# A change to a kernel

A Trainium2 kernel in raw Bass. Each change is traced through the code before it is run; then its result is given, and at the end why.

## The inputs

From the reference program:

~~~python
D_MODEL = 1024
BATCH = 1
SEQ = 512
DEPTH = 2
CHUNK = 64
N_META = 16
Q_BLOCK = 128
ROPE_THETA = 500000.0
NORM_EPS = 1e-6
POOL_WINDOWS = (2, 4, 8, 16)
POOL_GROUP = D_MODEL // 8
POOL_WIDTH = POOL_GROUP * len(POOL_WINDOWS)
DA_HEADS = 4
DA_DIM = 64
DA_VDIM = 2 * DA_DIM
DA_QK = DA_HEADS * 2 * DA_DIM
DA_WIDTH = DA_HEADS * DA_VDIM
DA_ROPE = DA_DIM // 4
DA_SUBLN_EPS = 1e-5
RW_HEAD = 64
RW_WIDTH = D_MODEL // 2
RW_HEADS = RW_WIDTH // RW_HEAD
RW_DECAY_LORA = 64
RW_A_LORA = 64
RW_GATE_LORA = 128
RW_SHIFT_WIDTH = 3 * RW_WIDTH + RW_DECAY_LORA + RW_A_LORA + RW_GATE_LORA
RW_SPLITS = (RW_WIDTH, 2 * RW_WIDTH, 3 * RW_WIDTH, 3 * RW_WIDTH + RW_DECAY_LORA,
             3 * RW_WIDTH + RW_DECAY_LORA + RW_A_LORA)
RW_GN_EPS = 64e-5
N_BRANCH = 3
BRANCH_WIDTH = 512
IN_PARTS = (POOL_WIDTH, DA_QK, DA_QK, DA_WIDTH, RW_SHIFT_WIDTH, N_BRANCH * D_MODEL)
IN_WIDTH = sum(IN_PARTS)
IN_SPLITS = tuple(int(s) for s in np.cumsum(IN_PARTS)[:-1])
D_FF = 2816
def setup_inputs(seed=0):
    out = dict(first_inputs(seed))
    for name, value in second_inputs(seed + 1).items():
        if name != "x":
            out[name + "_2"] = value
    return out
def setup_inputs(seed=0):
    import zlib
    import numpy as np
    out = dict(_drawn_inputs(seed))
    spreads = {}
    factors = {}
    for name, (base, spread) in spreads.items():
        noise = np.random.default_rng([zlib.crc32(name.encode()), seed]).standard_normal(out[name].shape)
        drawn = base * np.exp(spread * noise) if base else spread * noise
        out[name] = jnp.asarray(drawn.astype(out[name].dtype))
    for name, factor in factors.items():
        out[name] = (out[name] * factor).astype(out[name].dtype)
    return out
~~~

## The kernel

This version passes the check below. Parts that the changes do not touch are left out, as marked.

~~~python
import math
import numpy as np
import concourse.bass as bass
from concourse import mybir
from contextlib import ExitStack
F32 = mybir.dt.float32
F32R = mybir.dt.float32r
I32 = mybir.dt.int32
ALU = mybir.AluOpType
ACT = mybir.ActivationFunctionType
AX = mybir.AxisListType
MUL, ADD, SUB, MAX, MIN = ALU.mult, ALU.add, ALU.subtract, ALU.max, ALU.min
# ... lines 13 to 15 left out
FIRST = (0, 12)
ALPHA = 2.0 ** 0.25
BRANCHES = (1, 2, 0)
NFF = 22
# ... lines 20 to 25 stand in the diff
        nonlocal n
        at[name] = n
        n += w
    for l in range(2):
        for name, w in (("norm_mix", 8), ("norm_ffn", 8), ("pool_scale", 4), ("da_subln", 1), ("rw_mu", 14),
                        ("rw_w0", 4), ("rw_a0", 4), ("rw_k_k", 4), ("rw_k_a", 4), ("rw_r_k", 4),
                        ("rw_lnx_w", 4), ("rw_lnx_b", 4), ("ffn_conv", 132), ("da_lambda", 4)):
            add((name, l), w)
    for name, w in (("norm_final", 8), ("c_2", 8), ("ada_b_2", 48), ("b_in_2", 24), ("hgrn_lb_2", 4),
                    ("hgrn_norm_w_2", 1), ("conv_w_2", 124), ("conv_b_2", 4), ("conv_ln_g_2", 4),
                    ("conv_ln_b_2", 4), ("b_out_2", 8), ("ln1_g_2", 8), ("ln1_b_2", 8), ("ln2_g_2", 8),
                    ("ln2_b_2", 8), ("router_bias_2", 16), ("router_w_2", 128), ("route", 308)):
        add(name, w)
    return at, n
def const_plan():
    at, n = {}, 0
    for name, w in (("id", 128), ("one", 128), ("blk", 128), ("mA", 64), ("mAT", 64), ("mO", 64),
                    ("mUs", 64), ("mUi", 64), ("id64", 64), ("rot", 128), ("cos", T), ("sin", T), ("am", 64),
                    ("ic", 64), ("rs", T)):
# ... lines 45 to 51 stand in the diff
    return at, n
def consts(block):
    at, n = const_plan()
    c = np.zeros((128, n), np.float32)
    def put(name, a):
        o, w = at[name]
        c[:, o:o + w] = a
    p = np.arange(128)[:, None]
    q = np.arange(128)[None, :]
# ... lines 61 to 87 left out
    for g, w in enumerate((2, 4, 8, 16)):
        ic[g] = np.float32(1) / np.minimum(np.arange(1, 17), w).astype(np.float32)
    put("ic", ic.reshape(1, 64))
    t = np.arange(T)
    put("rs", np.where((t == 0) | ((t >= 16) & ((t - 16) % 64 == 0)), 0.0, 1.0)[None, :])
    if block == 0:
        return c
    t = np.arange(512)
    put("hrs", np.where(t % 128 == 0, 0.0, 1.0)[None, :])
# ... lines 97 to 105 stand in the diff
    def done(self, key):
        self.n += self.step
        assert self.at.setdefault(key, self.n) == self.n, key
        return self.sem, self.step
    def __getitem__(self, key):
        return self.sem, self.at[key] if self.known else self.at.get(key, 1)
class Awaits:
    def __init__(self, e, seen=()):
        self.e, self.seen = e, dict(seen)
    def wait_ge(self, sem, value):
        if self.seen.get(sem.name, 0) < value:
            self.seen[sem.name] = value
            self.e.wait_ge(sem, value)
class Counting:
    def op(self, *a, **k):
        return self
    wait_ge = then_inc = matmul = transpose = dma_start = indirect_dma_start = op
    tensor_tensor = tensor_scalar = scalar_tensor_tensor = copy_predicated = tensor_copy = tensor_reduce = op
    tensor_tensor_scan = preload_act_table_set = memset = reciprocal = activation = copy = sem_inc = op
    def value_load(self, *a, **k):
        return 0
# ... lines 127 to 131 left out
class Banks:
    def __init__(self, signals):
        self.s, self.at = signals, {}
# ... lines 135 to 137 left out
    def place(self, w, key, n=1, first=0):
        if not first <= self.next <= self.lim - n:
            self.next = first
        b = self.next
        self.next += n
        assert self.at.setdefault(key, b) == b, key
        self.await_empty(w, b, n)
        return b
    def even(self):
        self.next += self.next % 2
# ... lines 148 to 157 left out
        self.rows, self.index, self.n = [], {}, 0
# ... lines 159 to 182 left out
class Kernel:
    kept = (T, 512)
    def c(self, name):
        o, w = self.cat[name]
        return self.K[:, o:o + w]
# ... lines 188 to 190 left out
    def colr(self, name, a, b, l=None):
        o = self.cols_at[name if l is None else (name, l)]
        return self.COLS[:, o + a:o + b]
# ... lines 194 to 210 left out
def high_parts(k, e, w, upto):
    while k.hi_at < min(upto, len(k.slabs.rows)):
        i = k.hi_at
        k.hi_at += 1
        if k.slabs.rows[i][1]:
            n, hs = k.slabs.size(i), k.slabs.rows[i][4]
            w.wait_ge(*k.s[f"w{i % NRING}"][i])
            last = k.slabs.before(i)
# ... lines 219 to 244 left out
def project_beside(k, e, w, slabs, rhs, made, at, n=T, cut=False):
# ... lines 246 to 292 left out
def power_act(k, e, w, name, key, out, src, scale, eps, n=T):
# ... lines 294 to 296 left out
    e.activation(k.tv(out, n), src, ACT.Ln, scale=scale, bias=k.eps[eps]).then_inc(*s.done(key + ("log",)))
    w.wait_ge(*s[key + ("log",)])
    e.activation(out, out, ACT.Exp, scale=-0.5).then_inc(*s.done(key + ("rstd",)))
# ... lines 300 to 346 left out
def rms_dve(k, e, w, st, rs, high, key):
    s = k.s
    def scaled(q, name, cols):
# ... lines 350 to 358 left out
def scaled_result_dve(k, e, w, dst, b, made, done, n=T):
# ... lines 360 to 431 left out
def fill_act(k, e, w, l, at):
    s, f = k.s, k.fill[l]
    slabs, events = f.log[at]
    while k.fill_at["act"] < events:
# ... lines 436 to 456 left out
        else:
            w.wait_ge(*s["pool_pe"][l, i, "out", hi])
            w.wait_ge(*s["pool_dve"][l, i, "pooled"])
            e.activation(k.UU[i][:, 16 + a:16 + a + ln], k.PS[:, 6 + hi, 0:ln], ACT.Copy,
                         scale=k.col("pool_scale", i, l)).then_inc(*s["pool_act"].done((l, i, "out", hi)))
# ... lines 462 to 489 left out
def inputs_pe(k, e, w, l):
    s, banks = k.s, k.banks
    P, A, V = s["lin_pe"], s["lin_act"], s["lin_dve"]
# ... lines 493 to 517 left out
    first, st = slab(0), ("mix", l)
# ... lines 519 to 526 left out
    two = project_beside(k, e, w, slabs, k.hx, lambda q: s["part_dve"][l, "h", q], two_at, cut=True)
# ... lines 528 to 545 left out
    s, at = k.s, k.banks.at
    P, A, V = s["lin_pe"], s["lin_act"], s["lin_dve"]
# ... lines 548 to 589 left out
    s, at = k.s, k.banks.at
    P, A, V = s["lin_pe"], s["lin_act"], s["lin_dve"]
# ... lines 592 to 680 left out
def along(k, e, j, b, left, right, of, to, at=0):
    ck, cw = chunks(j)
    two = right.shape[-1] == 128
# ... lines 684 to 691 left out
def core_pe(k, e, w, l, fill):
    s, banks = k.s, k.banks
    P, V, A = s["core_pe"], s["core_dve"], s["core_act"]
# ... lines 695 to 697 left out
    for j, (t0, n) in enumerate(TILES):
# ... lines 699 to 785 left out
        last = "R"
        if j:
# ... lines 788 to 800 left out
            last = "XX"
# ... lines 802 to 815 left out
        for q in range(4):
            u = lambda part: lambda rows, g: U[rows, 4 * g + q, 64 * part:64 * part + 64]
            pq = lambda kind: lambda rows, g: k.bPQ[rows, 8 * g + 4 * kind + q, 0:cw]
            tok = lambda x: lambda rows, g: x[rows, q, 64 * g:64 * g + 64]
# ... lines 820 to 854 left out
    n, (ck, cw), at = TILES[j][1], chunks(j), k.banks.at
# ... lines 856 to 863 left out
    s, at = k.s, k.banks.at
    P, V, A = s["core_pe"], s["core_dve"], s["core_act"]
# ... lines 866 to 915 left out
    s, at = k.s, k.banks.at
    P, V, A = s["core_pe"], s["core_dve"], s["core_act"]
# ... lines 918 to 1037 left out
    s, at = k.s, k.banks.at
# ... lines 1039 to 1043 left out
        e.scalar_tensor_tensor(out=k.tv(k.T1[:, n]), in0=k.pv(at[l, "sum", n]), scalar=-1.0 / 64,
                               in1=k.tv(k.AH[:, n]), op0=MUL, op1=ADD).then_inc(*post.done((l, "centre", n)))
# ... lines 1046 to 1067 left out
    s, banks = k.s, k.banks
    P, V, A = s["att_pe"], s["att_dve"], s["att_act"]
# ... lines 1070 to 1154 left out
def attention_act(k, e, w, l, fill):
    s, at = k.s, k.banks.at
    P, V, A = s["att_pe"], s["att_dve"], s["att_act"]
# ... lines 1158 to 1182 left out
    def soft(u):
# ... lines 1184 to 1193 left out
        for c in range(2):
# ... lines 1195 to 1198 left out
            ins = e.activation(dst, src, ACT.Exp, bias=sc[0:n, 6 + c:7 + c], scale=0.125,
                               accum_out=sc[0:n, 8 + c:9 + c])
# ... lines 1201 to 1231 left out
    s, at = k.s, k.banks.at
    P, V, A, G = s["att_pe"], s["att_dve"], s["att_act"], s["att_pool"]
# ... lines 1234 to 1278 left out
        step = lambda name: V.done((l, name, u))
# ... lines 1280 to 1357 left out
def merge_pe(k, e, w, l):
    s, banks = k.s, k.banks
# ... lines 1360 to 1372 left out
    first = [slab(0), slab(1)]
    at = [banks.place(w, ("out", l, m), 2) for m in range(2)]
    two = project_beside(k, e, w, first, rhs, lambda q: s["part_dve"][l, "merged", q], at, T - t0)
# ... lines 1376 to 1413 left out
def merge_dve(k, e, w, l):
    s, at = k.s, k.banks.at
    own, n_own = slice(FIRST[l], T), T - FIRST[l]
# ... lines 1417 to 1465 left out
    s, banks = k.s, k.banks
# ... lines 1467 to 1473 left out
    s, at = k.s, k.banks.at
# ... lines 1475 to 1502 left out
    s, banks = k.s, k.banks
# ... lines 1504 to 1556 left out
def ffn_act(k, e, w, l):
    s, at = k.s, k.banks.at
    A = s["ffn_act"]
    own = slice(T - k.kept[l], T)
# ... lines 1561 to 1616 left out
def ffn_dve(k, e, w, l):
    s, at = k.s, k.banks.at
    V = s["ffn_dve"]
    n = k.kept[l]
    own = slice(T - n, T)
# ... lines 1622 to 1692 left out
def ffn_pool(k, e, w, l):
# ... lines 1694 to 1696 left out
    for f in range(NFF - 1):
        w.wait_ge(*s["ffn_act"][l, "silu", f])
        w.wait_ge(*s["ffn_dve"][l, "tap", f, 1, 0])
        own = slice(T - k.kept[l], T)
# ... lines 1701 to 1703 left out
    V = k.s["final_dve"]
# ... lines 1705 to 1727 left out
    A, V = k.s["final_act"], k.s["final_dve"]
# ... lines 1729 to 1755 left out
    s, banks, one = k.s, k.banks, k.c("one")
    P, V, A = s["final_pe"], s["final_dve"], s["final_act"]
# ... lines 1758 to 1781 left out
    s, at = k.s, k.banks.at
    P, V, A = s["final_pe"], s["final_dve"], s["final_act"]
# ... lines 1784 to 1800 left out
    e.activation(k.fstd, k.fstd, ACT.Exp, scale=-0.5).then_inc(*A.done("columns"))
def final_dve(k, e, w):
    s, at = k.s, k.banks.at
    P, V, A = s["final_pe"], s["final_dve"], s["final_act"]
# ... lines 1805 to 1814 left out
    def scaled(q):
# ... lines 1816 to 1818 left out
        e.scalar_tensor_tensor(out=k.UU2[:, q], in0=k.UU2[:, q], scalar=k.MOD[:, 8 + q:9 + q], in1=k.RS, op0=MUL,
                               op1=MUL).then_inc(*V.done(("scaled", q)))
# ... lines 1821 to 1836 left out
    e.tensor_scalar(k.fscale, k.fstd, ALPHA, None, MUL)
    e.scalar_tensor_tensor(out=k.fshift, in0=k.PS[:, at["final columns"], 0:4], scalar=ALPHA, in1=k.fstd, op0=MUL,
                           op1=MUL).then_inc(*V.done("columns"))
def zero_results(k, e, w):
    s, zt = k.s, k.zt
    w.wait_ge(*s["gate_out0"][0, 22])
# ... lines 1843 to 1849 stand in the diff
    squares_pe(k, e, w, st, tmp, nt, first)
def sums_pe(k, e, w, st, src, nt, made, first=0):
    s, banks = k.s, k.banks
    b = banks.place(w, (st, "sum"), 1, first)
# ... lines 1854 to 1856 left out
    ins.then_inc(*s["ln_pe"].done((st, "sum")))
    banks.emptied_by(b, 1, "ln_dve", (st, "centre", nt - 1))
def squares_pe(k, e, w, st, tmp, nt, first=0):
    s, banks = k.s, k.banks
# ... lines 1861 to 1865 left out
def ln_act(k, e, w, st, dst, tmp, rs, nt, width, scale, shift, func=ACT.Identity, after=None):
    s = k.s
    table_act(k, e)
    for q in range(nt):
        if q >= 2:
            w.wait_ge(*s["ln_pe"][st, q - 2])
        w.wait_ge(*s["ln_dve"][st, "centre", q])
# ... lines 1873 to 1876 left out
    for q in range(nt):
        w.wait_ge(*s["ln_dve"][st, "scaled", q])
        e.activation(dst(q), dst(q), func, scale=scale(q), bias=shift(q)).then_inc(*s["ln_act"].done((st, q)))
# ... lines 1880 to 1883 left out
def ln_dve(k, e, w, st, src, dst, rs, nt, width, after=None):
    s, at = k.s, k.banks.at
    V = s["ln_dve"]
    w.wait_ge(*s["ln_pe"][st, "sum"])
    for q in range(nt):
        e.scalar_tensor_tensor(out=dst(q), in0=k.PS[:, at[st, "sum"], 0:512], scalar=-1.0 / width, in1=src(q), op0=MUL,
                               op1=ADD).then_inc(*V.done((st, "centre", q)))
# ... lines 1891 to 1893 left out
        e.tensor_tensor(dst(q), dst(q), rs, MUL).then_inc(*V.done((st, "scaled", q)))
# ... lines 1895 to 1900 left out
    A = k.s["ln_act"]
# ... lines 1902 to 1911 left out
    V = k.s["ln_dve"]
# ... lines 1913 to 1915 left out
        e.tensor_tensor(a[0], a[0], a[1], ADD).then_inc(*V.done((st, "sum", i)))
        w.wait_ge(*V[st, "sum", i])
    e.tensor_scalar(k.stat(st, "mean", i), a[0], -1.0 / 1024, None, MUL).then_inc(*V.done((st, "mean", i)))
def rows_dve(k, e, w, st, i, src, tmp, dst, gain, shift, total=None):
    V = k.s["ln_dve"]
# ... lines 1921 to 1927 left out
    e.scalar_tensor_tensor(out=dst, in0=tmp, scalar=k.stat(st, "dev", i), in1=shift, op0=MUL, op1=ADD,
                           accum_out=total).then_inc(*V.done((st, "out", i)))
ORDER = [16, 20, 17, 21, 18, 22, 19, 23, 4, 5, 6, 7, 0, 1, 2, 3, 12, 13, 14, 15, 8, 9, 10, 11]
# ... lines 1931 to 1934 left out
def mixer_pe(k, e, w):
    s, banks = k.s, k.banks
# ... lines 1937 to 1944 left out
    two = dict(zip(ORDER, project_beside(k, e, w, slabs, rhs, lambda q: s["part_dve"]["u", q], two_at, 512)))
# ... lines 1946 to 1954 left out
    P, V, A = s["hgrn_pe"], s["hgrn_dve"], s["hgrn_act"]
# ... lines 1956 to 2028 left out
    banks.next = 4
# ... lines 2030 to 2039 left out
    s, banks = k.s, k.banks
# ... lines 2041 to 2087 left out
    s, at = k.s, k.banks.at
    A, V, P = s["hgrn_act"], s["hgrn_dve"], s["hgrn_pe"]
# ... lines 2090 to 2142 left out
        at = 4 + 2 * (lev % 2)
# ... lines 2144 to 2210 left out
def mixer_dve(k, e, w):
    s, at = k.s, k.banks.at
    A, V, P, C = s["hgrn_act"], s["hgrn_dve"], s["hgrn_pe"], s["conv_dve"]
# ... lines 2214 to 2227 left out
    taps, ready, last = [0] * 4, 0, 0
    def conv(n):
        nonlocal last
        for _ in range(n):
# ... lines 2232 to 2244 left out
            last = q
# ... lines 2246 to 2302 left out
                e.tensor_tensor_scan(k.Bm[:, h], k.c("hrs"), k.SF[:, h], 0.0, MUL, ADD).then_inc(*V.done(("gate", h)))
# ... lines 2304 to 2367 left out
    def own(i):
# ... lines 2369 to 2393 left out
    O = s["out2_dve"]
    def add(half, i):
        cols = slice(512 * half, 512 * half + 512)
        t, z = k.half[i % 2], k.z[i][:, cols]
        w.wait_ge(*s["out2_pe"]["z", half, i])
        if half or i >= 2:
            w.wait_ge(*(O["z", half, i - 2] if i >= 2 else O["z", 0, 2 + i]))
        e.tensor_tensor(t, k.PS[:, 4 * half + i, :], k.row["g1"][:, cols], MUL).then_inc(*O.done(("z", half, i, "scaled")))
        w.wait_ge(*O["z", half, i, "scaled"])
        w.wait_ge(*s["row_dve"]["x", i])
        e.scalar_tensor_tensor(out=z, in0=t, scalar=k.fshift[:, i:i + 1], in1=z, op0=ADD, op1=ADD,
                               accum_out=k.stat("ln1", ("first", "second")[half], i)).then_inc(*O.done(("z", half, i)))
# ... lines 2406 to 2449 left out
class Chain:
    def __init__(self, w, signal, stage):
        self.w, self.steps, self.stage, self.n = w, signal, stage, 0
    def after(self):
        if self.n:
            self.w.wait_ge(*self.steps[self.stage, self.n])
        self.n += 1
        return self.steps.done((self.stage, self.n))
    def on(self):
        self.n += 1
        return self.steps.done((self.stage, self.n))
    def ends(self):
        return self.stage, self.n
# ... lines 2463 to 2466 left out
    s, banks = k.s, k.banks
# ... lines 2468 to 2528 left out
def routing_dve(k, e, w):
    s = k.s
    R = k.R
    sg, sb, sel, cmb, slot = R[0], R[1], R[5], R[6], R[7]
    four, diag, tril, group, token, starts, places, names, home, beyond = [
# ... lines 2534 to 2536 left out
    own = lambda x: q2(x).unsqueeze(3).broadcast_to([128, 16, 4, 4])
# ... lines 2538 to 2540 left out
    step = Chain(w, D, "route")
# ... lines 2542 to 2568 left out
    step = Chain(w, D, "weight")
# ... lines 2570 to 2586 left out
    step = Chain(w, D, "slot")
    blocks, ci, first = k.r16[3:6]
# ... lines 2589 to 2606 left out
    step = Chain(w, D, "index")
# ... lines 2608 to 2617 left out
    e.tensor_tensor(k.hot, k.SL0[:, 0:4].unsqueeze(2).broadcast_to([128, 4, 128]),
                    places.unsqueeze(1).broadcast_to([128, 4, 128]), ALU.is_equal).then_inc(*t)
    w.wait_ge(*D[step.ends()])
    for i in range(4):
        e.scalar_tensor_tensor(out=k.hot[:, i], in0=places, scalar=k.SL0[:, 4 + i:5 + i], in1=k.hot[:, i],
                               op0=ALU.is_equal, op1=ADD).then_inc(*D.done("first slots" if i == 3 else ("first slots", i)))
    t = step.on()
    e.tensor_tensor(k.past, wide(k.SL, NB + 1), starts.unsqueeze(1).broadcast_to([128, 8, NB + 1]), ALU.is_ge).then_inc(*t)
    t = step.after()
    e.tensor_reduce(k.nth, k.past, AX.X, ADD).then_inc(*t)
    e.tensor_tensor(k.within, k.past[:, :, 0:NB], k.past[:, :, 1:NB + 1], SUB).then_inc(*step.on())
    t = step.after()
    e.scalar_tensor_tensor(out=k.nth, in0=k.nth, scalar=-128.0, in1=k.SL, op0=MUL, op1=ADD).then_inc(*t)
    e.tensor_tensor(k.what[:, :, 0:NB], k.within, wide(names, NB), MUL).then_inc(*step.on())
    e.tensor_tensor(k.what[:, :, NB:2 * NB], k.within, wide(k.CS, NB), MUL).then_inc(*step.on())
    w.wait_ge(*D[step.ends()])
    for n in range(2):
        c = slice(4 * n, 4 * n + 4)
        e.tensor_tensor(k.place[:, c], k.nth[:, c].unsqueeze(2).broadcast_to([128, 4, 128]),
                        places.unsqueeze(1).broadcast_to([128, 4, 128]), ALU.is_equal).then_inc(*D.done(("place", n)))
    expert_low(k, e, w, 0)
    w.wait_ge(*s["route_pe"]["table"])
    e.tensor_copy(k.tok, k.PS[:, 6, 0:NB]).then_inc(*D.done("tokens"))
    e.tensor_copy(k.WS, k.PS[:, 6, NB:2 * NB]).then_inc(*D.done("weights"))
    expert_low(k, e, w, 1)
# ... lines 2643 to 2650 stand in the diff
    e.tensor_scalar(k.ebf, k.ebf, 15.0, None, MIN).then_inc(*t)
    w.wait_ge(*D[step.ends()])
    e.tensor_copy(k.eb, k.ebf).then_inc(*D.done("experts"))
    expert_low(k, e, w, 2)
    turn_dve(k, e, w, 0)
    e.tensor_scalar(k.nblk, ci[:, 15:16], float(NEX), None, ADD).then_inc(*D.done("count"))
    e.tensor_copy(k.idx, k.SL).then_inc(*D.done("index"))
NRAW = 16
LEAD = 6
# ... lines 2660 to 2662 left out
def expert_high(k, e, w, *which):
    for g in which:
        if g < 12 * NB:
            raw, _, high = expert_slab(k, g)
            w.wait_ge(*k.s[f"expert{g % NRAW}"][g])
            if g >= 12:
                w.wait_ge(*k.s["moe_pe"]["slab", g - 12])
            elif g < 2:
                w.wait_ge(*k.s["route_pe"]["router", 3])
            elif 3 <= g < 7:
                w.wait_ge(*k.s["ln_dve"]["mod2", "out", 3])
            elif g in (7, 10):
                w.wait_ge(*k.s["u_out"][3])
                w.wait_ge(*k.s["moe_pe"][0, "rows", 1])
            elif g == 11:
                w.wait_ge(*k.s["route_pe"]["table"])
            e.copy(high, raw).then_inc(*k.s["moe_act"].done(("high", g)))
# ... lines 2680 to 2684 left out
            e.tensor_tensor(low, raw, high.bitcast(F32), SUB).then_inc(*k.s["moe_dve"].done(("low", g)))
# ... lines 2686 to 2708 left out
        e.tensor_tensor(low, src, high.bitcast(F32), SUB).then_inc(*k.s["moe_dve"].done((bk, "rows", part)))
def block_pe(k, e, w, bk):
    s, banks = k.s, k.banks
    P, V = s["moe_pe"], s["moe_dve"]
# ... lines 2713 to 2776 left out
def block_act(k, e, w, bk):
    s, at = k.s, k.banks.at
    P, V, A = s["moe_pe"], s["moe_dve"], s["moe_act"]
    g = 12 * bk
    def turned(half):
        if bk:
            w.wait_ge(*P["slab", g - 1])
        w.wait_ge(*P[bk, "turned", half])
# ... lines 2785 to 2790 stand in the diff
    w.wait_ge(*P["slab", g + 3])
    k.both = False
    e.activation(k.SI, k.PS[:, at["gate", bk], :], ACT.Silu).then_inc(*A.done((bk, "silu")))
    if bk + 1 < NB:
        turn_act(k, e, w, bk + 1)
    expert_high(k, e, w, g + 12, g + 13, g + 14)
    turned(0)
# ... lines 2798 to 2805 stand in the diff
    g = 12 * bk
    def product(half):
# ... lines 2808 to 2812 left out
        e.tensor_tensor(k.HB[:, cols], k.PS[:, at["up2", bk, half], 0:256], k.SI[:, cols], MUL).then_inc(
# ... lines 2814 to 2822 left out
    if bk + 1 < NB:
# ... lines 2824 to 2826 left out
    expert_low(k, e, w, g + 13)
    product(1)
# ... lines 2829 to 2841 stand in the diff
    if bk == 2:
        w.wait_ge(*k.s["u_out"][3])
        for i, name in ((3, "ln2_g"), (4, "ln2_b")):
            e.dma_start(k.row[name], k.rowsin[i].unsqueeze(0).broadcast_to([128, 1024])).then_inc(
                *k.s["row_c"].done(name))
    if bk + 1 < NB:
        fetch_rows(k, e, w, bk + 1)
def slab_free(k, w, g):
    s = k.s
    if g >= NRAW:
        w.wait_ge(*s["moe_pe"]["slab", g - NRAW])
# ... lines 2853 to 2858 left out
    elif g < 14:
        w.wait_ge(*s["ln_dve"]["ln1", "out", g - 10])
    else:
# ... lines 2862 to 2883 stand in the diff
    w.wait_ge(*s["route_dve"]["count"])
# ... lines 2885 to 2900 stand in the diff
                    e.sem_inc(s[own].sem, min(16, s[own].n - x))
# ... lines 2902 to 2920 stand in the diff
def two(x):
    return x.rearrange("p (a t) -> p a t", a=2)
def combine_pe(k, e, w):
    s = k.s
    def add(i, mat, x, first=False, last=False):
# ... lines 2926 to 2939 stand in the diff
        if i % 2:
            b = k.banks.at["token sum", i]
            w.wait_ge(*k.s["sum_pe"][i])
            e.activation(two(k.GB[i][1]), k.PS[:, b:b + 2, :], ACT.Identity, accum_out=k.stat("ln2", "sum", i)).then_inc(
                *A.done(("ln2", "sum", i)))
            w.wait_ge(*A["ln2", "sum", i])
            e.activation(k.stat("ln2", "mean", i), k.stat("ln2", "sum", i), ACT.Identity, scale=-1.0 / 1024).then_inc(
                *A.done(("ln2", "mean", i)))
        rows_act(k, e, w, "ln2", i, k.GB[i][1], A if i % 2 else k.s["ln_dve"])
# ... lines 2949 to 2966 stand in the diff
        w.wait_ge(*(s["ln_act"] if i % 2 else s["ln_dve"])["ln2", "mean", i])
        e.scalar_tensor_tensor(out=out, in0=k.GB[i][1], scalar=k.stat("ln2", "mean", i), in1=k.row["ln2_g"],
                               op0=ADD, op1=MUL).then_inc(*s["ln_dve"].done(("ln2", "centre", i)))
        w.wait_ge(*s["ln_act"]["ln2", "rstd", i])
        w.wait_ge(*s["ln_dve"]["ln2", "centre", i])
        for c in (slice(0, 512), slice(512, 1024)) if i == 3 else (slice(0, 1024),):
            e.scalar_tensor_tensor(out=out[:, c], in0=out[:, c], scalar=k.stat("ln2", "dev", i), in1=k.row["ln2_b"][:, c],
                                   op0=MUL, op1=ADD).then_inc(*s["ln_dve"].done(("ln2", "out", i, c.start)))
# ... lines 2975 to 2977 left out
    normed(1)
    normed(2)
# ... lines 2980 to 2994 stand in the diff
        nonlocal at
        step(k, e, w, l, at)
        at += 1
    return fill
def program_pe(k, e):
    w, s = Awaits(e), k.s
    w.wait_ge(*s["one"]["all"])
    for l in range(2):
# ... lines 3003 to 3012 left out
        w.wait_ge(*s["load"]["cst"])
        k.banks.lim = 6
# ... lines 3015 to 3018 left out
        k.banks.lim = 8
# ... lines 3020 to 3026 left out
def program_act(k, e):
    w, s = Awaits(e), k.s
    for l in range(2):
# ... lines 3030 to 3033 left out
        w.wait_ge(*s["load"]["cst"])
# ... lines 3035 to 3043 left out
    mixer_act(k, e, w)
    routing_act(k, e, w)
# ... lines 3046 to 3052 stand in the diff
    for value, x in k.eps.items():
        e.memset(x, value).then_inc(*s["consts"].done(value))
    for l in range(2):
# ... lines 3056 to 3059 left out
        w.wait_ge(*s["load"]["cst"])
# ... lines 3061 to 3077 left out
def program_pool(k, e):
    w, s = Awaits(e), k.s
# ... lines 3080 to 3095 left out
    w.wait_ge(*s["route_dve"]["tokens"])
    blocks(k, e, w, None, block_pool)
    combine_pool(k, e, w)
def program_sp(k, e):
    w, s = Awaits(e), k.s
    e.dma_start(k.K[:, 0:384], k.cst[:, 0:384]).then_inc(*s["one"].done("all"))
# ... lines 3102 to 3107 left out
    for i, row in enumerate(k.slabs.rows):
        if i == 3:
            e.dma_start(k.K[:, 384:nk], k.cst[:, 384:nk]).then_inc(*s["load"].done("cst"))
# ... lines 3111 to 3117 stand in the diff
            w.wait_ge(*s[name][key])
        if k.wts is not None:
            src = k.wts[off:off + 128 * n].rearrange("(p n) -> p n", n=n)
            e.dma_start(k.ring[:, i % NRING, 0:n], src).then_inc(*s[f"w{i % NRING}"].done(i))
# ... lines 3122 to 3124 left out
    k.weights = off
    blocks_sp(k, e, w)
    for i in range(4):
        for c in (slice(0, 512), slice(512, 1024)) if i == 3 else (slice(0, 1024),):
            w.wait_ge(*s["ln_dve"]["ln2", "out", i, c.start])
            e.dma_start(k.outp[128 * i:128 * i + 128, c], k.GB[i][0][:, c]).then_inc(*s["out"].done((i, c.start)))
    w.wait_ge(*s["out"][3, 512])
SIGNALS = ("consts", "ahead_pe", "rms_pe", "rms_act", "rms_dve", "part_act", "part_dve", "hi", "lo_dve", "lo_pool", "gate_pe", "gate_act",
# ... lines 3133 to 3135 left out
           "out_dve", "up_pe", "down_pe", "down_dve", "ffn_act", "ffn_dve", "ffn_pool", "ada_pe", "ada_dve", "ln_pe",
           "ln_act", "ln_dve", "in2_pe", "in2_act", "in2_dve", "conv_dve", "hgrn_pe", "hgrn_act", "hgrn_dve",
           "row_pe", "row_dve", "out2_pe", "out2_dve", "route_pe", "route_act", "route_dve", "moe_pe", "moe_act",
# ... lines 3139 to 3145 stand in the diff
    k.cols_at, ncol = col_plan()
    sbt = lambda name, n: ctx.enter_context(nc.sbuf_tensor(name, [128, n], F32))[:, :]
    k.COLS, k.K, k.MOD = sbt("COLS", ncol), sbt("CST", nk), sbt("MOD", 48)
    k.small, k.adab, stage = sbt("SMALL", 700), sbt("ADAB", 256), sbt("STAGE", 2 * T)
    k.stage = stage.rearrange("p (a t) -> p a t", a=2)
    k.zt = stage[:, 0:1024]
# ... lines 3152 to 3158 stand in the diff
    ctx.enter_context(nc.sbuf_tensor("MEM", [128, 16 * T + nb + 29600 + 16], F32))
    at = lambda name, kind, a, n: nc.alloc_sbuf_tensor_at(name, [128, n], kind, offset=base + 4 * a)[:, :]
    tiles = lambda x, n=8: x.rearrange("p (k t) -> p k t", k=n)
    k.Xf, k.Hf = at("X", F32, 0, 8 * T), at("H", F32, 8 * T, 8 * T)
    XRf, HRf = at("XR", F32R, 0, 8 * T), at("HR", F32R, 8 * T, 8 * T)
    k.X, k.H, k.XR, k.HR = [tiles(x) for x in (k.Xf, k.Hf, XRf, HRf)]
    rg, ar = 16 * T, 16 * T + nb
    ring, A = at("RING", F32, rg, nb), at("ARENA", F32, ar, 29600)
    ringR, highR = at("RINGR", F32R, rg, NRING * SLAB), at("HIGHR", F32R, rg + NRING * SLAB, NHIGH * SLAB)
    parts = {name: at(name, F32R, ar + a, n) for name, (a, n) in ARENA_R.items()}
    k.ring = tiles(ring[:, 0:NRING * SLAB], NRING)
# ... lines 3170 to 3185 left out
    k.scaled = {"mix": lambda q: before_core[:, q], "ffn": lambda q: k.H[:, q]}
# ... lines 3187 to 3189 left out
    def buf(n=512):
        nonlocal o
        o += n
        return A[:, o - n:o]
# ... lines 3194 to 3259 left out
    k.x1, k.u = [[x[:, 1024 * i:1024 * i + 1024] for i in range(4)] for x in (k.Xf, k.Hf)]
    k.row = dict(zip(("g1", "b_out", "ln1_g", "ln1_b", "sc2", "sh2"), wide(18552, 6)))
    k.row.update(zip(("g2", "ln2_g", "ln2_b"), [stage[:, 0:1024], *k.u]))
    parts_of = ("first", "second", "sum", "mean", "var", "dev")
    k.stat = lambda st, name, i: k.small[:, 64 + 24 * ("ln1", "mod2", "ln2").index(st) + 6 * i + parts_of.index(name):][:, 0:1]
    k.NBm, k.LB, k.DEm = k.small[:, 610:620], tiles(k.small[:, 620:640], 5), tiles(k.small[:, 0:16], 4)
    o = 0
    k.R = [buf(64).rearrange("p (t g e) -> p t g e", t=4, g=4) for _ in range(10)]
    k.r16, k.r4 = [buf(16) for _ in range(6)], [buf(4) for _ in range(3)]
# ... lines 3269 to 3277 stand in the diff
        6144 + 1024 * i for i in range(4)] + [11264, 12288]
    k.WL = [A[:, a:a + 1024] for a in raw]
    k.WR = [at(f"WR{i}", F32R, ar + a, 1024) for i, a in enumerate(raw)]
# ... lines 3281 to 3292 stand in the diff
    k.gates, k.xkeep = dram("gates", [48, 128, T]), dram("xkeep", [128, 8 * T])
    k.ug, k.ys = dram("ug", [512, 1024]), dram("ys", [NB * 128, 1024])
# ... lines 3295 to 3302 left out
def build(nc, xin, cols, cst, cst2, wmoe, rows, outp):
    ctx = ExitStack()
    with ctx:
        k = Kernel()
        k.xin, k.cols, k.cst, k.cst2, k.wmoe, k.rowsin, k.outp, k.wts = xin, cols, cst, cst2, wmoe, rows, outp, None
        memory(nc, ctx, k)
        k.s = {n: Signal(ctx.enter_context(nc.semaphore("s_" + n)), 16 if n in TRANSFERS else 1)
               for n in SIGNALS + TRANSFERS}
        k.slabs, k.banks = Slabs(), Banks(k.s)
# ... lines 3312 to 3323 left out
def pack_cols(inp):
    at, n = col_plan()
    c = np.zeros((128, n), np.float32)
    def put(key, a):
        a = np.reshape(a, (-1, 128))
        c[:, at[key]:at[key] + a.shape[0]] = a.T
# ... lines 3330 to 3358 left out
        for name, idx, k0, nk, c0, ncol in pieces:
# ... lines 3360 to 3369 left out
        parts.append(np.concatenate(cut, axis=1).reshape(-1))
    return np.concatenate(parts)
def pack_rows(inp):
    return np.stack([np.reshape(inp[x], 1024) for x in ("b_out_2", "ln1_g_2", "ln1_b_2", "ln2_g_2", "ln2_b_2")])
# ... lines 3374 to 3376 left out
    return np.stack([x.transpose(0, 2, 1, 3).reshape(16, 128, 4096) for x in a])
def kernel(**inputs):
# ... lines 3379 to 3382 left out
    cols, cst, cst2 = pack_cols(inp), consts(0), consts(1)
# ... lines 3384 to 3391 left out
    rows = dr("rows", (5, 1024), "ExternalInput")
# ... lines 3393 to 3398 left out
~~~

## The check

Each version is built for the chip and then run in the instruction-level simulator with its race detector on. The run must end, and the outputs must be finite and agree with the reference within bounds. A version can fail by a data race, a semaphore race, a deadlock, NaN or inf, wrong values, a read of memory that it has not written, or a refusal by the build. The simulator fills memory that was never written with NaN and refuses most reads of bytes that still belong to an earlier tile.

## Change 1, to the kernel above

~~~diff
--- before.py
+++ after.py
@@ -20,6 +20,8 @@
 NB = 23
 NEX = 16
 MINB = NEX
+FIXED = NEX - 1
+MOVED = NB - FIXED
 def col_plan():
     at, n = {}, 0
     def add(name, w):
@@ -45,7 +47,7 @@
         at[name] = (n, w)
         n += w
     m = at["cos"][0]
-    for name, w in (("hrs", 512), ("hm", 448), ("tri", 128), ("bi", NB - NEX)):
+    for name, w in (("hrs", 512), ("hm", 448), ("tri", 128), ("bi", MOVED)):
         at[name] = (m, w)
         m += w
     assert m <= n
@@ -97,9 +99,9 @@
     put("hm", np.concatenate([(p // (2 * m_) == np.arange(64)[None, :] // m_) & (p % (2 * m_) < m_)
                               for m_ in (64, 32, 16, 8, 4, 2, 1)], axis=1))
     put("tri", q > p)
-    put("bi", np.arange(NB - NEX)[None, :])
+    put("bi", np.arange(MOVED)[None, :])
     o = at["hrs"][0]
-    return c[:, o:o + 1088 + NB - NEX].copy()
+    return c[:, o:o + 1088 + MOVED].copy()
 class Signal:
     def __init__(self, sem, step=1):
         self.sem, self.step, self.n, self.at, self.known = sem, step, 0, {}, False
@@ -1843,7 +1845,7 @@
     w.wait_ge(*s["gate_out1"][0, 23])
     e.memset(zt, 0.0).then_inc(*s["zero_pool"].done("results"))
     w.wait_ge(*s["zero_pool"]["results"])
-    for i in range(MINB, NB):
+    for i in range(FIXED, NB):
         e.dma_start(k.ys[128 * i:128 * i + 128, :], zt).then_inc(*s["zero_results"].done("all" if i == NB - 1 else i))
 def ln_pe(k, e, w, st, src, tmp, nt, made, first=0):
     sums_pe(k, e, w, st, src, nt, made, first)
@@ -2643,8 +2645,8 @@
     w.wait_ge(*s["load"]["cst2"])
     step = Chain(w, D, "blocks")
     t = step.after()
-    e.tensor_tensor(k.cmp3, ci.unsqueeze(1).broadcast_to([128, NB - NEX, 16]),
-                    k.c("bi").unsqueeze(2).broadcast_to([128, NB - NEX, 16]), ALU.is_le).then_inc(*t)
+    e.tensor_tensor(k.cmp3, ci.unsqueeze(1).broadcast_to([128, MOVED, 16]),
+                    k.c("bi").unsqueeze(2).broadcast_to([128, MOVED, 16]), ALU.is_le).then_inc(*t)
     t = step.after()
     e.tensor_reduce(k.ebf, k.cmp3, AX.X, ADD).then_inc(*t)
     t = step.after()
@@ -2785,6 +2787,10 @@
         e.copy(k.HTH if half else k.HT2,
                k.PS[:, at["product", bk, half], 0:256].rearrange("p (k t) -> p k t", k=2)).then_inc(
             *A.done((bk, "turned", half)))
+    if bk:
+        w.wait_ge(*V[bk - 1, "out"])
+        o = 128 * (bk - 1 if bk <= FIXED else bk)
+        e.dma_start(k.ys[o:o + 128, :], k.YB).then_inc(*s["result"].done(bk - 1))
     expert_high(k, e, w, g + 6, g + 7, g + 10, g + 11)
     if bk:
         w.wait_ge(*V[bk - 1, "product", 1])
@@ -2798,8 +2804,31 @@
     expert_high(k, e, w, g + 15)
     turned(1)
     expert_high(k, e, w, g + 16, g + 17)
-    w.wait_ge(*V[bk, "out"])
-    e.dma_start(k.ys[128 * bk:128 * bk + 128, :], k.YB[bk % 2]).then_inc(*s[f"result{bk % 2}"].done(bk))
+    if 1 <= bk <= 4:
+        w.wait_ge(*s["ln_dve"]["mod2", "out", 3])
+        e.activation(k.x1[bk - 1], k.x1[bk - 1], ACT.Identity, scale=ALPHA).then_inc(*A.done(("scaled", bk - 1)))
+def last_places_dve(k, e, w):
+    step = Chain(w, k.s["moe_dve"], "last places")
+    beyond = k.r16[4][:, 15:16]
+    places = k.colr("route", 140, 268)
+    end = FIXED + MOVED
+    for x, place in ((k.tok, "tokens"), (k.WS, "weights")):
+        w.wait_ge(*k.s["route_dve"][place])
+        t = step.after()
+        e.tensor_copy(k.kept_at[:, 0:MOVED], x[:, FIXED:end]).then_inc(*t)
+        if x is k.tok:
+            w.wait_ge(*k.s["moe_pe"][0, "rows", 1])
+            t = step.after()
+            for i in range(4):
+                e.tensor_scalar(k.hot[:, i], places, 128.0 * i + 128.0, k.kept_at[:, 0:1], ADD, ALU.is_equal).then_inc(
+                    *(t if i == 0 else step.on()))
+        t = step.after()
+        e.scalar_tensor_tensor(out=k.early[:, 0:MOVED], in0=k.c("bi"), scalar=beyond, in1=k.kept_at[:, 1:MOVED + 1],
+                               op0=ALU.is_lt, op1=MUL).then_inc(*t)
+        e.tensor_scalar(k.late[:, 0:MOVED], k.c("bi"), beyond, k.kept_at[:, 0:1], ALU.is_equal, MUL).then_inc(*step.on())
+        t = step.after()
+        e.tensor_tensor(x[:, FIXED:end], k.early[:, 0:MOVED], k.late[:, 0:MOVED], ADD).then_inc(*t)
+    k.moved_at = step.ends()
 def block_dve(k, e, w, bk):
     s, at = k.s, k.banks.at
     P, V, A = s["moe_pe"], s["moe_dve"], s["moe_act"]
@@ -2829,13 +2858,19 @@
     expert_low(k, e, w, g + 14)
     turned()
     expert_low(k, e, w, g + 15, g + 16, g + 17)
-    if bk >= 2:
-        w.wait_ge(*s[f"result{bk % 2}"][bk - 2])
+    if bk == 2:
+        last_places_dve(k, e, w)
+    if bk:
+        w.wait_ge(*s["result"][bk - 1])
+    if bk >= FIXED:
+        w.wait_ge(*V[k.moved_at])
     w.wait_ge(*P["slab", g + 11])
-    e.scalar_tensor_tensor(out=two(k.YB[bk % 2]), in0=k.PS[:, at["down2", bk]:at["down2", bk] + 2, :],
+    e.scalar_tensor_tensor(out=two(k.YB), in0=k.PS[:, at["down2", bk]:at["down2", bk] + 2, :],
                            scalar=k.WS[:, bk:bk + 1], in1=two(k.row["g2"]), op0=MUL, op1=MUL).then_inc(*V.done((bk, "out")))
 def fetch_rows(k, e, w, bk):
     w.wait_ge(*k.s["moe_pe"][bk - 1, "rows", 1])
+    if bk == FIXED:
+        w.wait_ge(*k.s["moe_dve"][k.moved_at])
     e.indirect_dma_start(k.GG, None, k.ug, bass.IndirectOffsetOnAxis(ap=k.tok[:, bk:bk + 1], axis=0)).then_inc(
         *k.s["rows"].done(bk))
 def block_pool(k, e, w, bk):
@@ -2862,22 +2897,18 @@
         w.wait_ge(*s["ln_dve"]["mod2", "out", 3])
 def fetch_slabs(k, e, w, bk, which):
     s = k.s
-    if bk >= NEX:
-        at = e.value_load(k.eb[0:1, bk - NEX:bk - NEX + 1], min_val=0, max_val=NEX - 1)
+    if bk >= FIXED:
+        at = e.value_load(k.eb[0:1, bk - FIXED:bk - FIXED + 1], min_val=0, max_val=NEX - 1)
     for i in which:
         g = 12 * bk + i
         slab_free(k, w, g)
         cols = slice(1024 * (i % 4), 1024 * (i % 4) + 1024)
-        if bk < NEX:
+        if bk < FIXED:
             src = k.wmoe[i // 4, bk]
         else:
             src = k.wmoe[i // 4, bass.ds(at, 1)].rearrange("a p n -> (a p) n")
         e.dma_start(expert_slab(k, g)[0], src[:, cols]).then_inc(*s[f"expert{g % NRAW}"].done(g))
-def fetch_sp(k, e, w, bk):
-    fetch_slabs(k, e, w, bk, range(LEAD, 12))
-    if bk + 1 < NB:
-        fetch_slabs(k, e, w, bk + 1, range(LEAD))
-def blocks(k, e, w, own, body, transfers=()):
+def blocks(k, e, w, own, body):
     s = k.s
     for bk in range(MINB):
         body(k, e, w, bk)
@@ -2885,16 +2916,11 @@
     used = e.value_load(k.nblk[0:1, 0:1], min_val=MINB, max_val=NB)
     def rest(bk):
         before = s[own].n if own else 0
-        sent = {name: s[name].n for name in transfers}
         with e.If(used > bk):
             body(k, e, Awaits(e), bk)
             if bk + 1 < NB:
                 rest(bk + 1)
         with e.Else():
-            for name, n in sent.items():
-                e.wait_ge(s[name].sem, n)
-                for x in range(n, s[name].n, 16):
-                    e.sem_inc(s[name].sem, 16)
             if own and s[own].n > before:
                 e.wait_ge(s[own].sem, before)
                 for x in range(before, s[own].n, 16):
@@ -2902,19 +2928,19 @@
     rest(MINB)
 def blocks_sp(k, e, w):
     s = k.s
-    fetch_slabs(k, e, w, 0, range(LEAD))
     for bk in range(MINB):
-        if bk == MINB - 1:
+        if bk == FIXED:
             w.wait_ge(*s["route_dve"]["experts"])
-        fetch_sp(k, e, w, bk)
+        fetch_slabs(k, e, w, bk, range(12))
     w.wait_ge(*s["route_dve"]["count"])
     used = e.value_load(k.nblk[0:1, 0:1], min_val=MINB, max_val=NB)
     for bk in range(MINB, NB):
-        names = [f"expert{g % NRAW}" for g in range(12 * bk + LEAD, min(12 * bk + LEAD + 12, 12 * NB))]
-        sent = [(name, s[name].n) for name in names]
+        sent = [(f"expert{g % NRAW}", s[f"expert{g % NRAW}"].n) for g in range(12 * bk, 12 * bk + 12)]
         with e.If(used > bk):
-            fetch_sp(k, e, Awaits(e), bk)
+            fetch_slabs(k, e, Awaits(e), bk, range(12))
         with e.Else():
+            e.wait_ge(*s["result"][bk - 2])
+            e.sem_inc(s["result"].sem, 16)
             for name, n in sent:
                 e.wait_ge(s[name].sem, n)
                 e.sem_inc(s[name].sem, 16)
@@ -2926,14 +2952,15 @@
         for half in range(2):
             ins = mm(e, k.PS[:, k.banks.at["token sum", i] + half, :], mat, x[:, 512 * half:512 * half + 512], first, last)
         return ins
-    w.wait_ge(*s["sum_dve"]["unit"])
     for i in (1, 3):
         k.banks.place(w, ("token sum", i), 2)
-        add(i, k.unit, k.x1[i], first=True)
-    for i in (1, 3):
         w.wait_ge(*s[f"gather{i}"][i])
-        add(i, k.c("id"), k.GB[i][0])
-        add(i, k.c("id"), k.GB[i][1], last=True).then_inc(*s["sum_pe"].done(i))
+        add(i, k.c("id"), k.x1[i], first=True)
+    for i in (0, 2):
+        k.banks.place(w, ("token sum", i), 2)
+    w.wait_ge(*s["moe_dve"][NB - 1, "out"])
+    for i in range(4):
+        add(i, k.hot[:, i], k.YB, first=i % 2 == 0, last=True).then_inc(*s["sum_pe"].done(i))
 def combine_act(k, e, w):
     A = k.s["ln_act"]
     for i in range(4):
@@ -2949,18 +2976,14 @@
 def combine_dve(k, e, w):
     s = k.s
     V = s["sum_dve"]
-    w.wait_ge(*s["moe_dve"][NB - 1, "out"])
-    e.tensor_scalar(k.unit, k.c("id"), ALPHA, None, MUL).then_inc(*V.done("unit"))
     w.wait_ge(*s["row_c"]["ln2_b"])
     def summed(i):
         if i % 2 == 0:
-            ga, gb = k.GB[i]
+            b = k.banks.at["token sum", i]
+            w.wait_ge(*s["sum_pe"][i])
             w.wait_ge(*s[f"gather{i}"][i])
-            e.scalar_tensor_tensor(out=ga, in0=k.x1[i], scalar=ALPHA, in1=ga, op0=MUL, op1=ADD).then_inc(
-                *V.done((i, "first")))
-            w.wait_ge(*V[i, "first"])
-            e.scalar_tensor_tensor(out=gb, in0=gb, scalar=1.0, in1=ga, op0=MUL, op1=ADD,
-                                   accum_out=k.stat("ln2", "first", i)).then_inc(*V.done(i))
+            e.scalar_tensor_tensor(out=two(k.GB[i][1]), in0=k.PS[:, b:b + 2, :], scalar=1.0, in1=two(k.x1[i]), op0=MUL,
+                                   op1=ADD, accum_out=k.stat("ln2", "first", i)).then_inc(*V.done(i))
             mean_dve(k, e, w, "ln2", i, ("first",), V[i])
     def normed(i):
         out = k.GB[i][0]
@@ -2980,15 +3003,15 @@
     normed(3)
 def combine_pool(k, e, w):
     s = k.s
-    for i in range(2):
-        w.wait_ge(*s[f"result{i}"][NB - 2 + (NB - i) % 2])
-    w.wait_ge(*s["moe_dve"][NB - 1, "out"])
-    for i in range(4):
-        for n in range(2):
+    w.wait_ge(*s["result"][NB - 2])
+    w.wait_ge(*s["moe_act"]["scaled", 3])
+    for n in range(2):
+        for i in range(4):
             c = 4 * n + i
-            e.indirect_dma_start(k.GB[i][n], None, k.ys,
-                                 bass.IndirectOffsetOnAxis(ap=k.idx[:, c:c + 1], axis=0)).then_inc(
-                *s[f"gather{i}"].done(i if n else (i, "first")))
+            if n:
+                w.wait_ge(*s[f"gather{i}"][i, "first"])
+            e.indirect_dma_start(k.x1[i], None, k.ys, bass.IndirectOffsetOnAxis(ap=k.idx[:, c:c + 1], axis=0),
+                                 compute_op=ADD).then_inc(*s[f"gather{i}"].done(i if n else (i, "first")))
 def follow(step, k, e, w, l):
     at = 0
     def fill():
@@ -3046,7 +3069,7 @@
     expert_high(k, e, w, *range(LEAD - 1))
     turn_act(k, e, w, 0)
     expert_high(k, e, w, LEAD - 1)
-    blocks(k, e, w, "moe_act", block_act, ("result0", "result1"))
+    blocks(k, e, w, "moe_act", block_act)
     combine_act(k, e, w)
 def program_dve(k, e):
     w, s = Awaits(e), k.s
@@ -3111,7 +3134,7 @@
         if i == k.slabs.index["in2", ORDER[0]] + 2:
             o = k.cat["hrs"][0]
             w.wait_ge(*s["final_dve"]["weighted", NREF - 1])
-            e.dma_start(k.K[:, o:o + 1088 + NB - NEX], k.cst2).then_inc(*s["load"].done("cst2"))
+            e.dma_start(k.K[:, o:o + 1088 + MOVED], k.cst2).then_inc(*s["load"].done("cst2"))
         n = k.slabs.size(i)
         if i >= NRING:
             name, key = k.slabs.rows[i - NRING][3]
@@ -3139,7 +3162,7 @@
            "moe_dve", "final_pe", "final_act", "final_dve", "sum_dve", "sum_pe")
 TRANSFERS = ("load", "one", "cols", "x0", "x1", "x2", "x3", "gate_out0", "gate_out1", "regate0", "regate1", "regate2", "zero_results", "kept",
              "reload", "row_mod", "row_a", "row_b", "row_c", "row_d", "u_out", "gather0", "gather1", "gather2", "gather3",
-             "rows", "result0", "result1", "out",
+             "rows", "result", "out",
              *(f"expert{i}" for i in range(NRAW)), "w0", "w1", "w2", "w3", "w4")
 def memory(nc, ctx, k):
     k.cat, nk = const_plan()
@@ -3152,7 +3175,7 @@
     k.idx = ctx.enter_context(nc.sbuf_tensor("IDXI", [128, 8], I32))[:, :]
     k.nblk = ctx.enter_context(nc.sbuf_tensor("NBI", [128, 1], I32))[:, :]
     k.tok = ctx.enter_context(nc.sbuf_tensor("TOKI", [128, NB], I32))[:, :]
-    k.eb = ctx.enter_context(nc.sbuf_tensor("EBI", [128, NB - NEX], I32))[:, :]
+    k.eb = ctx.enter_context(nc.sbuf_tensor("EBI", [128, MOVED], I32))[:, :]
     k.PS = ctx.enter_context(nc.psum_tensor("PS", [128, 8, 512], F32))[:, :, :]
     base = (nc.sbuf_base + 63) // 64 * 64
     nb = (NRING + NHIGH) * SLAB
@@ -3269,9 +3292,11 @@
     k.pairs = [buf(256).rearrange("p (n i j) -> p n i j", n=16, i=4) for _ in range(3)]
     k.turn, k.picked, k.over4 = tiles(buf(128), 2), tiles(buf(128), 2), tiles(buf(64), 16)
     k.CS, k.SL, k.nth, k.WS = buf(8), buf(8), buf(8), buf(NB)
-    k.past, k.within = tiles(buf(8 * NB + 8)), tiles(buf(8 * NB))
+    past = buf(8 * NB + 8)
+    k.past, k.within = tiles(past), tiles(buf(8 * NB))
+    k.kept_at, k.early, k.late = [past[:, 16 * i:16 * i + MOVED + 1] for i in range(3)]
     k.what, k.place = tiles(buf(16 * NB)), tiles(A[:, 3976:5000])
-    k.cmp3, k.ebf = tiles(buf((NB - NEX) * 16), NB - NEX), buf(NB - NEX)
+    k.cmp3, k.ebf = tiles(buf(MOVED * 16), MOVED), buf(MOVED)
     k.SL0, k.hot = buf(8), tiles(buf(), 4)
     assert o <= 3976
     raw = [24696 + 1024 * i for i in range(4)] + [5000, 16504, 17528, 10240, 18552, 19576] + [
@@ -3281,12 +3306,11 @@
     k.WH = [at(f"WH{i}", F32R, ar + a, 1024) for i, a in enumerate((13312, 14336, 15360, 20600, 21624, 22648, 23672))]
     k.WH += [at("HXG", F32R, 8 * T + 2048, 1024), None, None, at("HXH", F32R, 8 * T + 3072, 1024), parts["HX"]]
     k.GB = [(k.WL[2 * i], k.WL[2 * i + 1]) for i in range(4)]
-    k.YB = [ring[:, 5120 + 1024 * i:6144 + 1024 * i] for i in range(2)]
+    k.YB = ring[:, 5120:6144]
     k.GG = ring[:, 0:1024]
     UBR = at("UBR", F32R, rg + 1024, 4096)
     k.UB = [[tiles(UBR[:, 2048 * i + 1024 * x:2048 * i + 1024 * x + 1024]) for x in range(2)] for i in range(2)]
     k.HB, k.SI = ring[:, 7168:7680], ring[:, 8704:9216]
-    k.unit = k.SI[:, 0:128]
     k.HT2 = tiles(ring[:, 7680:7936], 2)
     k.HTH, k.HTL = [tiles(at(name, F32R, rg + a, 256), 2) for name, a in (("HTH", 7936), ("HTL", 8192))]
     dram = lambda name, shape: nc.dram_tensor(name, shape, F32).ap()
~~~

### Trace

1. Hunks in order.
- `FIXED = 15`, `MOVED = 8`; `bi`, `cmp3`, `ebf` and `EBI` grow from 7 to 8 columns.
- Zeroed `ys` blocks become 15..22.
- `block_act` stores the previous block's result, from the single `YB`, on `result`; blocks 1..4 also scale `x1`.
- `last_places_dve` rewrites `tok`, `WS` and `hot`.
- `block_dve` and `fetch_rows` gain waits.
- SP loses the look-ahead. Its Else increments `result`; the Else bodies of the other engines lose `transfers`.
- Combine accumulates gathers into `x1` by DMA and adds `YB` through `hot` on PE. It places four PSUM pairs, and `unit` goes.
- `kept_at`, `early` and `late` lie over `past`.

2. Space. From `o = 0`: R 640, r16 96, r4 12 gives 748. Pairs 768 gives 1516; turn, picked and over4 give 1836; CS, SL, nth and WS give 1883; past 192 and within 184 give 2259; what 368 gives 2627. Then cmp3 128, ebf 8, SL0 8 and hot 512 reach 3283, below the asserted 3976. The constants end at 1088 + 8 columns from `cos`, inside cos, sin, am, ic and rs.

3. Are the block contents right? Slots 0..15 are the first blocks of each expert and 16+j are extras. `ebf` counts `ci <= bi`, capped at 15. For bi < beyond it names the extra's expert, and at bi = beyond it gives 15. `early` takes `kept_at[1 + j]`, slot 16+j, while j < beyond. `late` puts slot 15 at j = beyond. With used = 16, beyond = 0 and block 15 is expert 15. With used = 23, beyond = 7: blocks 15..21 are slots 16..22 and block 22 is expert 15. The tables agree.

4. Does `kept_at[:, 8]` read unwritten bytes? The copy fills 0:8 and `early` reads 1:9. Column 8 was written by the `k.past` comparison as 0 or 1. At j = 7 the test `7 < beyond` is false since beyond is at most 7, so the product is 0. It is finite and harmless. `tok` is int32 and the others fp32; VectorE converts them. Both pointer-scalar forms use fp32 SBUF scalars.

5. Chain ordering. The copy is waited on by `after`. The first hot operation carries that tick and the next three use `on`. `early` waits for the last of them, and the final add waits for `late`, behind `early` on the same queue. The second copy waits for the first add. `hot` is overwritten only after `moe_pe[0, "rows", 1]`, the end of block 0's row selection. The selecting lines are left out. Pool waits for `moved_at` before reading column 15, and DVE does so before `WS[:, 15]`.

6. The meaning of `hot`. Earlier, `nth = -128 * count + SL` is compared with `places`. With starts 0, 128, ... the count is block + 1, so `places` spans -128..-1. Then `places + 128*i + 128` is token 128*i + c. An empty place has tok 0 and WS 0, so its YB row is 0. Output row c receives YB of its token's place, as the matmul computes `lhsT.T @ rhs`.

7. Result stores. Block bk stores b = bk - 1: b = 0..14 to rows 128*b, and b = 15 (bk = 16) to row block 16. Extras land at 16+j. Slot 15 stays zero because the memset range now starts at 15, and the last block arrives through YB. One writer serves each stored row block, after its zeroing if the wait for `zero_results` is where needed; that wait is in lines left out.

8. Values of `result`. Block bk raises it to 16*bk. DVE block 1 waits 16 before overwriting YB; block 15 waits 240. ACT issues that DMA after `V[bk - 1, "out"]`, which does not need DVE's current wait, so there is no cycle. With used = 16, SP Else 16 waits `result[14]` = 240 and raises it to 256; Else 22 reaches 352 = `result[21]`. With used = 23 ACT's block 22 supplies 352. Every SP increment follows a full prior count, so partial DMA counts do not mix.

9. The removed look-ahead. Slab order on SP is still 0, 1, 2, ...; only the branch points move. Block 15's ACT still asks `expert_high` for slabs 192..197. If block 16 is unused, who raises those semaphores? SP's Else waits for each prior value and adds 16. It first needs `result[14]`, issued at the start of ACT's block 15, before those waits. The copies then read old, landed slabs whose output is not used. `expert_low` g + 13..g + 17 on DVE subtracts the high part, so it follows those ACT reads before DVE reuses WL as GB. `eb` is waited for at bk = 15 before its first `value_load`.

10. Accumulating gathers. GpSimd issues them, the side the Trainium skill's DMA page assigns accumulation to. That page warns that nothing holds the destination bytes between read and write. The second gather of each i waits for `gather{i}` `(i, "first")`, and both follow `moe_act["scaled", 3]`. PE and DVE wait for the second. The scaling follows `mod2 out 3`. Source indices may repeat. `idx` was written on DVE before the blocks, and `result[21]` lies behind later DVE signals, so dropping the `moe_dve` wait leaves it ordered.

11. Combine on PE. The hot product waits `moe_dve[22, "out"]`. In a skipped path DVE's Else waits for its earlier count before adding, so YB of the last executed block is complete. Each odd group is first x1, then hot without first; even groups hold one product and DVE adds x1. All operands are SBUF fp32, and DVE has a single PSUM input.

12. Can the four pairs collide? They fill all eight banks. From an even `next` they are disjoint; from an odd one the wrap would overlap the first pair. Also, the x1 products for 1 and 3 no longer wait for DVE's last read of down2, except through `await_empty`. The placements of `block_pe` and `emptied_by` are left out, so neither suspicion can be followed further. `Banks.even` exists, and down2 is addressed as a pair.

13. `moved_at` is set by DVE's pass and read by Pool's; the pass order in `build` is left out. It is a small risk.

14. Weighing. Contents, indices, semaphore totals and skipped paths close. The riskiest new access is the accumulating gather into `x1`, closed by `w.wait_ge(*s[f"gather{i}"][i, "first"])`. The open risk is the PSUM placement of step 12. The forecast is a pass; a bank race would be the likeliest failure.

Verdict before the run: it passes the check (chance of passing: 75 in 100).

### Result

The version read memory that it had not written, or went out of bounds.

~~~text
RuntimeError: Attempt to read data for sbuf tensor ARENA_54 (id: 22) accessed memory that's potentially conflicting with
  - WR14_87 (line 3183, 
~~~

## Trying a fix

The message, cut after "line 3183,", reports a read of `ARENA` bytes still owned by `WR14`. `WL[14]` and `WR14` share word 11264. Each block's ACT and DVE still split the next block's slabs 0 to 5 (`expert_high` and `expert_low` up to g + 17). With the look-ahead removed, SP's Else for the first unused block u only raises their semaphores. Slab 12u + 2 falls on ring 14 for u = 17 or 21, where local slab 10 left its low part through `WR14`. Locals 8 and 9 likely stay unsplit, so slabs 12u and 12u + 1 pass first. Step 9's "old, landed slabs" overlooks that overwrite. The six slabs must really be loaded, and only while block u - 1 runs: loads in every Else could overwrite `GB`. Hence `fetch_sp` returns, with its Else window shifted and the `experts` wait one block earlier.

~~~diff
--- before.py
+++ after.py
@@ -2909,4 +2909,8 @@
             src = k.wmoe[i // 4, bass.ds(at, 1)].rearrange("a p n -> (a p) n")
         e.dma_start(expert_slab(k, g)[0], src[:, cols]).then_inc(*s[f"expert{g % NRAW}"].done(g))
+def fetch_sp(k, e, w, bk):
+    fetch_slabs(k, e, w, bk, range(LEAD, 12))
+    if bk + 1 < NB:
+        fetch_slabs(k, e, w, bk + 1, range(LEAD))
 def blocks(k, e, w, own, body):
     s = k.s
@@ -2929,14 +2933,16 @@
 def blocks_sp(k, e, w):
     s = k.s
+    fetch_slabs(k, e, w, 0, range(LEAD))
     for bk in range(MINB):
-        if bk == FIXED:
+        if bk == FIXED - 1:
             w.wait_ge(*s["route_dve"]["experts"])
-        fetch_slabs(k, e, w, bk, range(12))
+        fetch_sp(k, e, w, bk)
     w.wait_ge(*s["route_dve"]["count"])
     used = e.value_load(k.nblk[0:1, 0:1], min_val=MINB, max_val=NB)
     for bk in range(MINB, NB):
-        sent = [(f"expert{g % NRAW}", s[f"expert{g % NRAW}"].n) for g in range(12 * bk, 12 * bk + 12)]
+        names = [f"expert{g % NRAW}" for g in range(12 * bk + LEAD, min(12 * bk + LEAD + 12, 12 * NB))]
+        sent = [(name, s[name].n) for name in names]
         with e.If(used > bk):
-            fetch_slabs(k, e, Awaits(e), bk, range(12))
+            fetch_sp(k, e, Awaits(e), bk)
         with e.Else():
             e.wait_ge(*s["result"][bk - 2])
~~~

Every slab that the last used block splits is now loaded into `WL` first. Slab order and counts are unchanged; Else 22 covers only its six remaining slabs. The look-ahead index reaches at most column 7 of the eight in `eb`. DVE's low parts end before `out`, which gates the later writes into `GB`. The chief risk is a fault not yet reached: the four PSUM pairs, accumulation into `x1`, or the moved last block in the combine. A pass is somewhat likelier than not. Chance of passing: 66 in 100.

The patched version failed with a data race.

~~~text
PsumBankConflict: PSUM bank conflict (core 0): Activation READ(PS) and the earlier PE WRITE(PS) both use PSUM bank 3, partitions 0-31, and nothing orders them: the earlier instruction is PE instruction #20685 and engine Activation is only synchronized with PE instructions through #20683. Two engines may not access one 2048-byte PSUM bank within the same 32-partition quadrant at the same time, reads included and whether or not their bytes overlap (here partitions 0-127 on PE and 0-127 on Activation): the bank is one single-ported RAM per partition and the hardware does not arbitrate. On trn2 the NEFF runs to completion and NRT reports TRAINIUM_NC_ERROR_TYPE_PSUM_COLLISION (NRT_EXEC_COMPLETED_WITH_ERR, code 1004), a colliding read can return corrupted data and a colliding Activation or DVE write is mostly dropped; measured for every pairing of a PE write, an Activation read or write and a DVE read or write in one block, clean across quadrants and across banks. Order the two with a semaphore wait, or put them on different banks. (neuron-cc's scheduler fences such pairs, in a pass concou
~~~

### A second try, on top of the first

The `WR14` read is gone and the run now reaches the combine, so the first fault is cured and one that it hid shows: step 12's odd wrap. The message, cut at "in a pass concou", sets an ACT read of bank 3 against a PE write, #20685, two after the synchronized #20683. ACT reads pair 1 after `sum_pe[1]`, likely #20683; the next two products are `hot` for i = 2, so #20685 is likely its second half. A `next` of 3 gives this: pair 1 takes 3-4, pair 3 takes 5-6, 7 exceeds `lim - 2` = 6, pair 0 wraps to 0-1 and pair 2 takes 2-3. The change set it off by placing four pairs where two stood. Four pairs need every bank, so the first must start even; `banks.even()` before them supplies that, whereas a wait would leave the overlapping partial sums.

~~~diff
--- before.py
+++ after.py
@@ -2959,4 +2959,5 @@
             ins = mm(e, k.PS[:, k.banks.at["token sum", i] + half, :], mat, x[:, 512 * half:512 * half + 512], first, last)
         return ins
+    k.banks.even()
     for i in (1, 3):
         k.banks.place(w, ("token sum", i), 2)
~~~

From 3, `even` moves `next` to 4, and the pairs become 4-5, 6-7, 0-1 and 2-3: disjoint over all eight banks, so no reader meets a later product. `place` still calls `await_empty` for each pair, which likely covers block 22's last readers of those banks. What remains open is the rest of the combine: the sums accumulated into `x1` and the moved block's numbers. The trace closed those, so a pass is likely. Chance of passing: 80 in 100.

The patched version passed the check.

Both faults are cured, though not run on a chip; `banks.even()` passed only together with `fetch_sp`. The price is the change's removal of the look-ahead. "must really be loaded" is too strong: splitting them inside their own block would also serve. "overlapping partial sums" is false at a start of 3: PE finishes i = 1 before i = 2, so a wait for ACT's read would also do, and "the first must start even" is too strong. That locals 8 and 9 stay unsplit is borne out by `block_act`, whose `expert_high` calls name neither; the products' numbering was a guess, since `mm` is left out.

## Why change 1 failed

Two rules decide. Most reads of bytes last written under another tensor's name are refused; this comes from the check. Before the change, SP sent the next block's first `LEAD` slabs inside the executed branch, so each split found fresh raw bytes.

The second rule is that two engines may not use one PSUM bank in the same quadrants unordered. The Trainium skill's PSUM page says that the hardware does not arbitrate. Two pairs placed from an odd bank stayed disjoint; four placed from bank 3 did not.

On a chip, semaphores order the stale copies and they fill operands of a block that never runs, so for the first fault likely only the checker objects; the PE lines are left out and no chip run was made. The bank collision would be a real error there.

The trace in hindsight. Step 9 met the first fault's place and closed it wrongly: "The copies then read old, landed slabs whose output is not used." The DMA had landed, but the raw form was assumed to be still there. `k.WR = [at(f"WR{i}", F32R, ar + a, 1024) for i, a in enumerate(raw)]` beside `k.WL` from the same list, with `expert_low` writing `low` from `raw`, showed that the slot could hold another tensor's data. Unused output does not excuse a read that the check refuses.

"only the branch points move" was true of the slab order, but that move was the fault and its effect was passed over: slabs 192 to 197 went from unconditional fetches to conditional ones, and each later block's first six slabs moved into that block's own branch. Step 14's claim that "skipped paths close" was therefore false as well.

Step 12's suspicion of an odd `next` was sound for 1, 3 and 5 and was left open, and step 14 named a bank race as the likeliest failure. Step 12's "from an odd one the wrap would overlap the first pair" is too broad: from 7, `place` wraps to 0 at once and the pairs stay disjoint. The second run bears the suspicion out: a start at 3 fits the reported conflict. `even` changes nothing at an even `next`, so the pass shows that `next` was odd; that it was 3 is inferred from the message, since the placements in `block_pe` are left out.

To carry over. When a prefetch is shortened and a skipped branch raises its semaphores instead, compare the furthest slab each executed body reads with the furthest one really fetched, and check under which tensor name the slot's bytes were last written. When pairs are to fill every PSUM bank at once, make the first start even; where two pairs must share a bank, finish the first one's sum and order the second one's write after its last read.
